# A change to a kernel

A Trainium2 kernel in raw Bass. Each change is traced through the code before it is run; then its result is given, and at the end why.

## The inputs

From the reference program:

~~~python
D_MODEL = 1024
BATCH = 1
SEQ = 1024
DEPTH = 2
DEC_BATCH = 8
DEC_SEQ = 8
PAST_LEN = 1024
PAGE_SIZE = 128
N_A_LAYERS = DEPTH // 2
N_B_LAYERS = DEPTH - N_A_LAYERS
N_HEADS = 16
HEAD_DIM = D_MODEL // N_HEADS
CONV_WIDTH = 3
D_FF = -(-8 * D_MODEL // (3 * 256)) * 256
PLE_DIM = 256
Q_BLOCK = 128
EPS = 1e-6
FORGET_BIAS_INIT = 3.0
kernel_name = "yoco_shortconv_forgetting_attn_step"
_drawn_inputs = setup_inputs
def setup_inputs(seed: int = 0) -> dict:
    key = jax.random.key(seed)
    ks = jax.random.split(key, 28)
    n_pages = PAST_LEN // PAGE_SIZE
    n_used = DEC_BATCH * n_pages
    n_pool = n_used + n_used // 4
    def nrm(k, shape, scale):
        return jax.random.normal(k, shape, jnp.float32) * scale
    return {
        'x_prompt': nrm(ks[0], (BATCH, SEQ, D_MODEL), 1.0),
        'x_sample': nrm(ks[1], (DEC_BATCH, DEC_SEQ, D_MODEL), 1.0),
        'state_conv': nrm(ks[2], (N_A_LAYERS, DEC_BATCH, CONV_WIDTH - 1, D_MODEL), 1.0),
        'cache_k': nrm(ks[3], (n_pool, PAGE_SIZE, N_HEADS, HEAD_DIM), 1.0),
        'cache_v': nrm(ks[4], (n_pool, PAGE_SIZE, N_HEADS, HEAD_DIM), 1.0),
        'cache_logf': jax.nn.log_sigmoid(FORGET_BIAS_INIT + nrm(ks[5], (n_pool, PAGE_SIZE, N_HEADS), 1.0)),
        'page_table': jax.random.permutation(ks[6], n_pool)[:n_used].reshape(DEC_BATCH, n_pages).astype(jnp.int32),
        'p_prompt': nrm(ks[7], (DEPTH, BATCH, SEQ, PLE_DIM), 1.0),
        'p_sample': nrm(ks[8], (DEPTH, DEC_BATCH, DEC_SEQ, PLE_DIM), 1.0),
        'norm_g': 1.0 + nrm(ks[9], (DEPTH, 4, D_MODEL), 0.02),
        'w_in': nrm(ks[10], (N_A_LAYERS, D_MODEL, 3 * D_MODEL), D_MODEL ** -0.5),
        'w_conv': nrm(ks[11], (N_A_LAYERS, CONV_WIDTH, D_MODEL), CONV_WIDTH ** -0.5),
        'w_out': nrm(ks[12], (N_A_LAYERS, D_MODEL, D_MODEL), D_MODEL ** -0.5),
        'g_kv': 1.0 + nrm(ks[13], (D_MODEL,), 0.02),
        'w_k': nrm(ks[14], (D_MODEL, D_MODEL), D_MODEL ** -0.5),
        'w_v': nrm(ks[15], (D_MODEL, D_MODEL), D_MODEL ** -0.5),
        'w_f': nrm(ks[16], (D_MODEL, N_HEADS), D_MODEL ** -0.5),
        'b_f': FORGET_BIAS_INIT + nrm(ks[17], (N_HEADS,), 0.1),
        'w_q': nrm(ks[18], (N_B_LAYERS, D_MODEL, D_MODEL), D_MODEL ** -0.5),
        'w_o': nrm(ks[19], (N_B_LAYERS, D_MODEL, D_MODEL), D_MODEL ** -0.5),
        'w_gate': nrm(ks[20], (DEPTH, D_MODEL, D_FF), D_MODEL ** -0.5),
        'w_up': nrm(ks[21], (DEPTH, D_MODEL, D_FF), D_MODEL ** -0.5),
        'w_down': nrm(ks[22], (DEPTH, D_FF, D_MODEL), D_FF ** -0.5),
        'w_ple': nrm(ks[23], (DEPTH, PLE_DIM, D_MODEL), PLE_DIM ** -0.5),
        'w_ple_gate': nrm(ks[24], (DEPTH, D_MODEL, D_MODEL), D_MODEL ** -0.5),
    }
def setup_inputs(seed=0):
    import zlib
    import numpy as np
    out = dict(_drawn_inputs(seed))
    spreads = {}
    factors = {'g_kv': 2.74}
    for name, (base, spread) in spreads.items():
        noise = np.random.default_rng([zlib.crc32(name.encode()), seed]).standard_normal(out[name].shape)
        drawn = base * np.exp(spread * noise) if base else spread * noise
        out[name] = __import__('jax').numpy.asarray(drawn.astype(out[name].dtype))
    for name, factor in factors.items():
        out[name] = (out[name] * factor).astype(out[name].dtype)
    return out
~~~

## The kernel

This version passes the check below. Parts that the changes do not touch are left out, as marked.

~~~python
from contextlib import ExitStack
import concourse.bass as bass
from concourse import mybir
F32 = mybir.dt.float32
F32R = mybir.dt.float32r
I32 = mybir.dt.int32
ALU = mybir.AluOpType
ACT = mybir.ActivationFunctionType
AX_X = mybir.AxisListType.X
ds = bass.ds
P = 128
D = 1024
C = D // P
SEQ = 1024
NB, NQ = 8, 8
NS = NB * NQ
T = SEQ + NS
H, DH = 16, 64
# ... lines 19 to 25 left out
NT = len(TILES)
TOKB = [(128 * i, 128) for i in range(8)] + [(SEQ, NS)]
NTB = len(TOKB)
# ... lines 29 to 31 left out
SLAB0, BLK0 = {}, {}
_s = _b = 0
for _name, _ns, _nb in STAGES:
    SLAB0[_name], BLK0[_name] = _s, _b
    _s, _b = _s + _ns, _b + _nb
SLABS, BLKS = _s, _b
RAWS = 2
HLS = 2
# ... lines 40 to 48 left out
ROW_G, ROW_KV, ROW_CONV, ROW_STATE, NVEC = 0, 8, 9, 12, 28
REG = C * T * 4
B0 = 16640
A_H, A_XH, A_XL, A_Y, A_G = (B0 + i * REG for i in range(5))
A_RAW = B0 + 5 * REG
A_WH = A_RAW + RAWS * 4096
A_WL = A_WH + HLS * 4096
A_STG = A_WL + HLS * 4096
A_MISC = A_STG + 8192
def trunk(nc, ins, outs):
# ... lines 59 to 63 left out
    kT_dram = nc.dram_tensor("kT_scratch", [D, T], F32).ap()
    fsum_dram = nc.dram_tensor("fsum_scratch", [2, H, SEQ], F32R).ap()
    def sb(name, shape, dt, off):
        return nc.alloc_sbuf_tensor_at(name, shape, dt, offset=off)
# ... lines 68 to 72 left out
    vT = sb("vT", [P, C, T], F32, A_Y)
    qo = sb("qo", [P, C, T], F32, A_G)
# ... lines 75 to 114 left out
    ident = misc("ident", [P, P])
# ... lines 116 to 124 left out
    lf = misc("lf", [P, NTB, H])
    bf = misc("bf", [H, 1])
    ptab = misc("ptab", [1, NB * NPG], I32)
    segm = misc("segm", [H, NS])
    one16 = misc("one16", [H, 1])
    fsum_new = misc("fsum_new", [H, NS])
    conv_rows = sb("conv_rows", [2 + 2 * NB, D], F32, A_STG)
    fz = sb("fz", [H, T], F32, A_G + 6 * T * 4)
    flog = sb("flog", [H, T], F32, A_G + 7 * T * 4)
    k_raw = sb("k_raw", [P, SEQ], F32, A_RAW + 4096)
    q_raw = sb("q_raw", [P, SEQ], F32, A_WH + 4096)
    k_hh = [sb(f"k_hh{i}", [P, SEQ], F32R, A_XH + 16384 * i) for i in range(2)]
# ... lines 137 to 153 stand in the diff
    sprob = sb("sprob", [P, NK + NS], F32, A_Y)
    o_rows = sb("o_rows", [P, 2 * P], F32, A_WL + 4096)
    sstat = sb("sstat", [P, 8], F32, A_Y + 4704)
    kpage = [sb(f"kpage{i}", [P, D], F32, A_Y + 4736 + 4096 * i) for i in range(4)]
    k_newT = sb("k_newT", [P, C, NS], F32, A_Y + 21120)
    lf_page = sb("lf_page", [P, NPG, H], F32, A_Y + 23168)
    nexpand = sb("nexpand", [H, P], F32, A_Y + 23680)
    qsel = sb("qsel", [NQ, P], F32, A_Y + 24192)
# ... lines 162 to 171 left out
    with ExitStack() as ctx:
        psum = ctx.enter_context(nc.psum_tensor("psum", [P, 8, 512], F32))
        def sem(name):
            return ctx.enter_context(nc.semaphore(name))
        def acc(b, t):
            return psum[:, 3 * (b % 2) + t, 0:TILES[t][1]]
        raw_landed = [sem(f"raw_landed{i}") for i in range(RAWS)]
        hi_ready = sem("hi_ready")
        lo_ready = sem("lo_ready")
        slab_used = sem("slab_used")
        acc_ready = sem("acc_ready")
        acc_free = sem("acc_free")
        consts = sem("consts")
# ... lines 185 to 189 left out
        rows_stored = [sem(f"rows_stored{i}") for i in range(2)]
# ... lines 191 to 207 left out
        kT_stored = sem("kT_stored")
        wf_landed, wf_hi_s, wf_lo_s = sem("wf_landed"), sem("wf_hi_s"), sem("wf_lo_s")
        f_acc, f_z = sem("f_acc"), sem("f_z")
        f_act, f_step = sem("f_act"), sem("f_step")
        f_stored = sem("f_stored")
        f_tr = sem("f_tr")
# ... lines 214 to 226 stand in the diff
        vpage_landed = [sem(f"vpage_landed{i}") for i in range(NPG)]
        lfpage_landed = sem("lfpage_landed")
        qbd_zero, qbd_ready = sem("qbd_zero"), sem("qbd_ready")
# ... lines 230 to 236 left out
        passed = sem("passed")
        block = ctx.enter_context(nc.Block())
        TR_X, TR_K, TR_V, TR_Y = 0, NTB, 2 * NTB, 3 * NTB
        ROWS0 = {TR_K: 0, TR_V: NTB - 8, TR_Y: NTB + 1}
        QBS = (7, 6, 1, 0, 5, 4, 3, 2)
        NI = len(QBS)
        NITEMS, NPAIRS = NI * H, NI * H // 2
        NG, HEADG = [], 0
# ... lines 245 to 254 left out
        def s_view(i):
            nk = (QBS[i % NI] + 1) * P
            b = S_AT[i % NI]
            return psum[:, b, 0:nk] if nk <= 512 else psum[:, b:b + 2, :].rearrange("p a b -> p (a b)")[:, 0:nk]
        def groups(i):
            nb = QBS[i % NI] + 1
            g = HEADG * (i // NI) + NG[i % NI]
# ... lines 262 to 271 stand in the diff
            if isinstance(b, int) and b == 0:
                return 13, 7, 6
            return b * 21 + 10, b * 11 + 5, b * 10 + 5
# ... lines 275 to 279 left out
        def _(sp):
            def cols(w, c0, n=P, k=C):
                return w[:, ds(c0, n)].rearrange("(k p) n -> p k n", p=P)
            def load(n, slot, src, k, width):
                if isinstance(n, int) and n < RAWS:
                    pass
                else:
                    sp.wait_ge(lo_ready, n + 1)
                sp.dma_start(raw[slot][:, :].rearrange("p (k n) -> p k n", k=k), src)\
                    .then_inc(raw_landed[slot], 16)
            def plain(name, w, skip=0, take=C):
                for m in range(skip, take):
                    load(SLAB0[name] + m, m % 2, cols(w, m * P), C, P)
# ... lines 293 to 317 left out
            def ple(layer):
                rows = w_ple[layer].rearrange("(k p) n -> p k n", p=P)
                for u in range(2):
                    load(SLAB0[f"pp{layer}"] + u, u, rows[:, :, u * 512:(u + 1) * 512], 2, 512)
                plain(f"pg{layer}", w_ple_gate[layer])
            ffn("ffn0", 0)
            ple(0)
            plain("k", w_k)
            plain("q", w_q[0])
            plain("v", w_v)
# ... lines 328 to 333 stand in the diff
                for pg in range(NPG):
                    sp.wait_ge(kpage_used, b * NPG + (pg + 1))
                    page = sp.value_load(ptab[0:1, ds(b * NPG + pg, 1)], min_val=0, max_val=POOL - 1)
                    sp.dma_start(kpage[pg % 4][:, :], k_pages[ds(page, 1)].rearrange("o t d -> (o t) d"))\
                        .then_inc(kpage_landed[pg % 4], 16)
            sp.wait_ge(so_taken, 4 * NB)
            plain("o", w_o[0], 1)
# ... lines 341 to 343 left out
        def _(pool):
            def mask(t, pattern, base, cm, op=ALU.is_ge, fill=MASKED):
                pool.affine_select(out=t, in_=t, compare_op=op, fill=fill, base=base, pattern=pattern,
                                   channel_multiplier=cm).then_inc(consts, 1)
            for tb, (t0, n) in enumerate(TOKB):
                dst = x_nat[:, tb, :] if tb < 8 else xs_nat[:, :]
                src = x_prompt[0, t0:t0 + n, :] if tb < 8 else x_sample.rearrange("b t d -> (b t) d")
                if tb == 3:
                    for r0, n_, s in ((ROW_G, 8, norm_g.rearrange("l k d -> (l k) d")),
# ... lines 353 to 355 left out
                        pool.dma_start(vec_nat[r0:r0 + n_, :], s).then_inc(vec_landed, 16)
                pool.dma_start(dst, src).then_inc(x_landed[tb], 16)
                if tb == 0:
                    pool.memset(ident[:, :], 0.0).then_inc(consts, 1)
                    pool.memset(ones[:, :], 1.0).then_inc(consts, 1)
                    pool.memset(eps_c[:, :], EPS).then_inc(consts, 1)
                    pool.wait_ge(consts, 3)
# ... lines 363 to 369 left out
            def ffn(layer, y_free):
                pool.wait_ge(rb_used, y_free)
                pool.memset(y[:, :, :], 0.0).then_inc(y_zero, 1)
                pool.wait_ge(acc_ready, NT * (BLK0[f"pp{layer}"] - C))
# ... lines 374 to 378 left out
            def store_rows(tr0, prompt, sample):
                for tb, (t0, n) in enumerate(TOKB):
# ... lines 381 to 384 left out
                    pool.dma_start(dst, rows_out[r % 2][0:n, :]).then_inc(rows_stored[r % 2], 16)
            pool.wait_ge(acc_free, ACCS + NT * (BLK0["k"] + 8))
            pool.dma_start(kT_dram.rearrange("(c p) t -> p c t", p=P), y[:, :, :]).then_inc(kT_stored, 16)
            pool.wait_ge(f_step, 2)
            pool.dma_start(logf_prompt[0].rearrange("(b p) h -> p b h", p=P), lf[:, 0:8, :])\
                .then_inc(f_stored, 16)
            pool.dma_start(logf_sample.rearrange("b t h -> (b t) h"), lf[P - NS:P, 8, :]).then_inc(f_stored, 16)
            store_rows(TR_K, k_prompt[0].rearrange("t h d -> t (h d)"), k_sample.rearrange("b t h d -> (b t) (h d)"))
            pool.wait_ge(wf_lo_s, 1)
            pool.memset(causal[:, :], 0.0).then_inc(consts, 1)
            pool.wait_ge(consts, 5)
            mask(causal[:, :], [[-1, P]], 0, 1)
            pool.wait_ge(f_step, 7)
# ... lines 398 to 437 stand in the diff
                if tb < 8:
                    pool.dma_start(v_prompt[0, t0:t0 + n].rearrange("t h d -> t (h d)"), v_keys[:, tb, :])\
                        .then_inc(v_stored, 16)
                else:
                    pool.dma_start(v_sample.rearrange("b t h d -> (b t) (h d)"), rows_out[NTB % 2][0:n, :])\
                        .then_inc(rows_stored[NTB % 2], 16)
            v_pages = cache_v.rearrange("n t h d -> n t (h d)")
            def load_lf(b):
                for pg in range(NPG):
                    page = pool.value_load(ptab[0:1, ds(b * NPG + pg, 1)], min_val=0, max_val=POOL - 1)
                    pool.dma_start(lf_page[:, pg, :], cache_logf[ds(page, 1)].rearrange("o t h -> (o t) h"))\
                        .then_inc(lfpage_landed, 16)
            def load_v(b):
                for pg in range(NPG):
                    pool.wait_ge(spv_done, b * (NPG + 1) + (pg + 1))
# ... lines 453 to 458 stand in the diff
            pool.wait_ge(consts, 9)
            mask(nexpand[:, :], [[1, H], [0, NQ]], 0, -1, ALU.not_equal, -1.0)
            mask(qsel[:, :], [[0, H], [1, NQ]], 0, -1, ALU.not_equal, 1.0)
            mask(wmask[:, :], [[1, 120]], -56, 0)
            pool.wait_ge(consts, 12)
            mask(wmask[:, :], [[-1, 120]], 56, 1)
            for r in range(2):
                pool.wait_ge(rows_stored[r], 16 * 5)
            for i in range(2):
                pool.memset(qdiag[i][:, :, :], 0.0).then_inc(qbd_zero, 1)
            pool.dma_start(k_newT[:, :, :], kT_dram[:, SEQ:T].rearrange("(c p) t -> p c t", p=P))\
                .then_inc(new_landed, 16)
# ... lines 471 to 483 stand in the diff
            with pool.Fori(0, NB - 1) as b:
                pool.wait_ge(cum_ready, b + 1)
                pool.sem_inc(passed, 1)
# ... lines 487 to 491 left out
            pool.wait_ge(rows_stored[0], 16 * (NTB + 1))
            pool.wait_ge(rows_stored[1], 16 * NTB)
# ... lines 494 to 496 left out
        def _(act_e):
            A = nc.scalar.activation
            def hi(n2, slot, gain=None):
                act_e.wait_ge(raw_landed[slot], n2 * 16 + 16)
                act_e.wait_ge(slab_used, n2 * 2 + (slot + 1))
                if gain is None:
                    A(w_hi[slot][:, :], raw[slot][:, :], ACT.Copy).then_inc(hi_ready, 1)
# ... lines 504 to 508 left out
            def hi_run(n, count, gain=None):
                for j in range(n, n + count):
                    hi(j // 2, j % 2, gain)
# ... lines 512 to 627 left out
            def ple(layer):
# ... lines 629 to 640 left out
                for m in range(C):
# ... lines 642 to 644 left out
                    for t, (t0, n) in enumerate(TILES):
                        q = (layer * C + m) * NT + t
                        act_e.wait_ge(acc_ready, NT * (b0 + 2 * m + 1) + t + 1)
                        if q >= NT:
                            act_e.wait_ge(ple_added, q + 1 - NT)
                        A(act[:, t0:t0 + n], acc(b0 + 2 * m + 1, t), ACT.Sigmoid).then_inc(ple_sig, 1)
# ... lines 651 to 664 left out
            hi_run(SLAB0["q"], 1, ROW_G + 4)
            act_e.wait_ge(f_z, NT)
            A(flog[:, :], fz[:, :], ACT.Abs).then_inc(f_act, 1)
            act_e.wait_ge(f_act, 1)
            A(flog[:, :], flog[:, :], ACT.Exp, scale=-1.0).then_inc(f_act, 1)
            act_e.wait_ge(f_act, 2)
            A(flog[:, :], flog[:, :], ACT.Ln, bias=ones[0:H, :]).then_inc(f_act, 1)
            for m in range(C):
# ... lines 673 to 698 stand in the diff
                        act_e.wait_ge(pt_ready, g + 1)
                        if i >= 4:
# ... lines 701 to 719 stand in the diff
                act_e.wait_ge(st_ready, count)
                A(kT[pg // 4][:, 0:4, (pg % 4) * P:(pg % 4 + 1) * P],
                  psum[:, 4, :].rearrange("p (c t) -> p c t", c=4), ACT.Copy).then_inc(st_act, 1)
            def sample_exps(b, par):
                act_e.wait_ge(ss_max, b + 1)
                A(sprob[:, 0:NK], psum[:, 2 * par:2 * par + 2, :].rearrange("p a b -> p (a b)"), ACT.Exp,
                  bias=sstat[:, 2:3], accum_out=sstat[:, 3:4]).then_inc(ss_exp, 1)
                A(sprob[:, NK:NK + NS], psum[:, 6, 0:NS], ACT.Exp,
                  bias=sstat[:, 2:3], accum_out=sstat[:, 4:5]).then_inc(ss_exp, 1)
            def sample_probT(b, count):
                act_e.wait_ge(spv_done, b * (NPG + 1) + NPG + 1)
                act_e.wait_ge(st_ready, count + 1)
                A(sprobT[:, 0:4, :], psum[:, 4, :].rearrange("p (c t) -> p c t", c=4), ACT.Copy).then_inc(st_act, 1)
                act_e.wait_ge(st_ready, count + 3)
                A(sprobT[0:NS, 8, :], psum[0:NS, 4, 0:P], ACT.Copy).then_inc(st_act, 1)
            def out_back(b):
                act_e.wait_ge(so_tr, b + 1)
                cols = ds(b * NQ + SEQ, NQ)
                for i in range(2):
                    A(qo_pairs(0, DH, i, cols), po_pairs(0, DH, i), ACT.Copy).then_inc(so_taken, 1)
            def next_in(b, count):
# ... lines 741 to 743 left out
                A(lf_pageT[:, 0:512], psum[0:H, 4, :], ACT.Copy).then_inc(st_act, 1)
# ... lines 745 to 782 left out
        def _(dve):
# ... lines 784 to 786 left out
            def lo(n2, slot, gain=None):
# ... lines 788 to 791 left out
                else:
                    for c in range(C):
                        part = slice(c * P, (c + 1) * P)
# ... lines 795 to 873 left out
            with dve.Fori(0, C // 2) as i:
                for u in range(2):
                    m = i * 2 + u
                    mm = ds(m, 1)
# ... lines 878 to 882 left out
                    def after(k):
# ... lines 884 to 935 left out
            def plain(name, dst, gain_next, scale=None, gain=None, squares=None, after=None, two=False):
                n0, b0 = SLAB0[name], BLK0[name]
                for m in range(C):
                    if two and m == 0:
                        pass
                    elif m < C - 1:
                        lo_run(n0 + m + 1, 1, gain)
                    elif gain_next != "none":
                        lo_run(n0 + m + 1, 1, gain_next)
                    for t, (t0, n) in enumerate(TILES):
                        tile_ready(b0 if two and m < 2 else b0 + m, t, t == NT - 1, two and m < 2,
                                   1 if two and m == 1 else 0)
                        if scale is None:
                            V.tensor_copy(dst[:, m, t0:t0 + n], acc(b0 + m, t)).then_inc(acc_free, 1)
                        else:
                            V.tensor_scalar(dst[:, m, t0:t0 + n], acc(b0 + m, t), scale, None, ALU.mult)\
                                .then_inc(acc_free, 1)
                    if squares and m > 1:
                        add_squares(squares, m - 1)
                    if after:
                        after(m)
                if squares:
                    add_squares(squares, C - 1)
# ... lines 959 to 1060 left out
            for t, (t0, n) in enumerate(TILES):
                dve.wait_ge(f_acc, t + 1)
                V.tensor_scalar(fz[:, t0:t0 + n], psum[0:H, 6 + t % 2, 0:n], bf[:, 0:1], None, ALU.add).then_inc(f_z, 1)
            dve.wait_ge(f_act, 3)
            V.scalar_tensor_tensor(flog[:, :], fz[:, :], 0.0, flog[:, :], ALU.min, ALU.subtract)\
                .then_inc(f_step, 1)
            def key_row(m):
                if m == 0:
                    dve.wait_ge(f_tr, 1)
                    V.tensor_copy(lf[:, :, :], psum[:, 6, 0:NTB * H].rearrange("p (b n) -> p b n", b=NTB))\
                        .then_inc(f_step, 1)
                row(TR_K, m, 7)
            plain("q", qo, ROW_KV, scale=SCALE, gain=ROW_G + 4, after=key_row)
            row(TR_K, 8, 7)
            V.memset(segm[:, :], 1.0).then_inc(f_step, 1)
            V.memset(one16[:, :], 1.0).then_inc(f_step, 1)
# ... lines 1077 to 1097 stand in the diff
                V.reduce_max(nmx[:, i % 4:i % 4 + 1], s_view(i), AX_X, negate=True).then_inc(s_max, 1)
            def take_probT(i):
                for g, kb, nb in groups(i):
                    if g % 2:
                        dve.wait_ge(pt_ready, g + 1)
                        if i >= 4:
# ... lines 1104 to 1133 stand in the diff
                dve.wait_ge(st_ready, count)
                dve.sem_inc(kpage_used, 1)
                V.tensor_copy(kT[pg // 4][:, 4:8, (pg % 4) * P:(pg % 4 + 1) * P],
                              psum[:, 5, :].rearrange("p (c t) -> p c t", c=4)).then_inc(st_dve, 1)
            def queries(b, par):
                cols = ds(b * NQ + SEQ, NQ)
                qd = qdiag[par][:, :, :].rearrange("p (j i) n -> p j i n", i=2)
                for i in range(2):
                    copy(qd[0:DH, :, i, 16 * i:16 * i + NQ], qo_pairs(0, DH, i, cols)).then_inc(qbd_ready, 1)
                    copy(qd[DH:P, :, i, 16 * i + NQ:16 * i + 2 * NQ], qo_pairs(DH, P, i, cols)).then_inc(qbd_ready, 1)
            def sample_max(b, par):
# ... lines 1145 to 1147 left out
                V.reduce_max(sstat[:, 1:2], psum[:, 6, 0:NS], AX_X, negate=True).then_inc(sp_step, 1)
                dve.wait_ge(sp_step, b * 4 + 2)
                V.tensor_tensor(sstat[:, 2:3], sstat[:, 0:1], sstat[:, 1:2], ALU.min).then_inc(ss_max, 1)
            def row_sums(b):
                dve.wait_ge(ss_exp, b * 2 + 4)
                V.tensor_tensor(sstat[:, 5:6], sstat[:, 3:4], sstat[:, 4:5], ALU.add).then_inc(sp_step, 1)
                dve.wait_ge(sp_step, b * 4 + 3)
                V.reciprocal(sstat[:, 6:7], sstat[:, 5:6]).then_inc(sp_step, 1)
            def sample_out(b, count):
# ... lines 1157 to 1160 left out
                V.tensor_scalar(o_rows[:, :], psum[:, 7, 0:2 * P], sstat[:, 6:7], None, ALU.mult).then_inc(so_rows, 1)
            def out_back(b):
                dve.wait_ge(so_tr, b + 1)
                cols = ds(b * NQ + SEQ, NQ)
                for i in range(2):
                    copy(qo_pairs(DH, P, i, cols), po_pairs(DH, P, i)).then_inc(so_taken, 1)
# ... lines 1167 to 1227 left out
        def _(pe):
            M = nc.tensor.matmul
# ... lines 1230 to 1233 left out
            def slab(n, slot):
                pe.wait_ge(lo_ready, n + (RAWS + 1))
            def tile_in_parts(blocks, xh, xl, xs0, t):
# ... lines 1237 to 1244 left out
                for out, slot in blocks:
# ... lines 1246 to 1248 left out
                    ins.then_inc(acc_ready, 1)
# ... lines 1250 to 1255 left out
            def block8(blk, par, slot, xh, xl, xs0=None):
                for t, (t0, n) in enumerate(TILES):
# ... lines 1258 to 1263 left out
                        ins = three(acc(par, t), w_hi[slot][:, k], w_lo[slot][:, k],
                                    xh[:, c, t0:t0 + n], xl[:, c, t0:t0 + n], c == 0, c == C - 1)
                    ins.then_inc(acc_ready, 1)
# ... lines 1267 to 1274 stand in the diff
                    for half in range(2):
                        for c in range(4):
                            ins = src_of(tb, t0, n, half, c, 2 * (g % 3) + half)
                        ins.then_inc(tr_ready, 1)
            def norm(name, seq):
                all_ones = ones[:, 0:1].broadcast_to([P, P])
                for k, (kind, t) in enumerate(seq):
# ... lines 1282 to 1286 left out
                    if kind == "post" or name == "n_kv":
                        pe.wait_ge(psq_added, 7 * PQ[name] + 7)
                        M(out, all_ones, SSUM[name][:, t0:t0 + n], start=True, stop=True).then_inc(post_sum, 1)
                        continue
                    for j in range(4):
# ... lines 1292 to 1294 left out
                        M(out, all_ones, sqp[q % 2][:, 1, 0:n], start=False, stop=j == 3).then_inc(sq_used, 1)
            pe.sem_inc(sq_used, 2)
            pe.wait_ge(consts, 4)
# ... lines 1298 to 1317 left out
            def plain(name, xh, xl, xs0=None, after=None, two=False, start=0):
                if two:
                    first_two(SLAB0[name], BLK0[name], xh, xl, xs0)
                for m in range(2 if two else start, C):
                    slab(SLAB0[name] + m, m % 2)
                    block8(BLK0[name] + m, m, m % 2, xh, xl, xs0)
                    if after:
                        after(m)
# ... lines 1326 to 1425 left out
            def key_row(tb):
                g, (t0, n) = TR_K + tb, TOKB[tb]
                if tb == 0:
                    pe.wait_ge(f_step, 1)
# ... lines 1430 to 1432 left out
                    ins.then_inc(f_tr, 1)
                    pe.wait_ge(f_step, 2)
# ... lines 1435 to 1438 left out
                        ins = out_of(y)(tb, t0, n, half, c, 6 + half)
                    ins.then_inc(tr_ready, 1)
            pe.wait_ge(acc_free, ACCS + NT * (BLK0["k"] + 8))
# ... lines 1442 to 1447 stand in the diff
                pe.wait_ge(tr_dve, TR_V)
                for tb in range(8):
                    ins = nc.tensor.transpose(psum[0:H, 6 + tb // 4, (tb % 4) * P:(tb % 4 + 1) * P], lf[:, tb, :],
                                              ident[:, :])
                    if tb % 4 == 3:
# ... lines 1453 to 1463 stand in the diff
                if i % NI == 0:
                    pe.wait_ge(aug_landed[hh], 32 * (g // 2 + 1))
                    pe.wait_ge(low_split, 2 * g + 2)
                if i >= S_BACK[i % NI]:
                    pe.wait_ge(exp_done, i - S_BACK[i % NI] + 1)
                qs = slice(qb * P, (qb + 1) * P)
                for part in range((qb + 4) // 4):
# ... lines 1471 to 1474 left out
                    M(out, q_hl[hh][:, qs], k_hh[hh][:, k0:k1], start=True, stop=False)
                    M(out, q_high[hh][:, qs], k_low[hh][:, k0:k1], start=False, stop=not diag)
                    if diag:
                        M(psum[:, b + part, k1 - k0 - P:k1 - k0], ident_r[:, :], causal_r[:, :], start=False,
                          stop=True).then_inc(s_ready, 1)
            def transpose_probs(i):
                pe.wait_ge(exp_done, i + 1)
# ... lines 1482 to 1509 stand in the diff
                if i + 2 < NITEMS:
                    scores(i + 2)
# ... lines 1512 to 1518 stand in the diff
            pe.wait_ge(pt_dve, HEADG * H // 2)
            pe.wait_ge(o_taken, NPAIRS)
            pe.wait_ge(consts, 13)
            pe.wait_ge(new_landed, 32)
            def page(b, pg, na, nv):
                pe.wait_ge(kpage_landed[pg % 4], b * 32 + 16 * (pg // 4 + 1))
                for half in range(2):
                    pe.wait_ge((st_act, st_dve)[half], (na, nv)[half] + 1)
                    for c in range(4):
                        f0 = (4 * half + c) * P
                        ins = nc.tensor.transpose(psum[:, 4 + half, c * P:(c + 1) * P], kpage[pg % 4][:, f0:f0 + P],
                                                  ident[:, :])
# ... lines 1531 to 1651 left out
    arrays, ins, outs = {}, [], []
# ... lines 1653 to 1661 left out
~~~

## The check

Each version is built for the chip and then run in the instruction-level simulator with its race detector on. The run must end, and the outputs must be finite and agree with the reference within bounds. A version can fail by a data race, a semaphore race, a deadlock, NaN or inf, wrong values, a read of memory that it has not written, or a refusal by the build. The simulator fills memory that was never written with NaN and refuses most reads of bytes that still belong to an earlier tile.

## Change 1, to the kernel above

~~~diff
--- before.py
+++ after.py
@@ -137,17 +137,17 @@
     k_low = [sb(f"k_low{i}", [DH + 4, SEQ], F32R, A_XH + 16384 * i + 4096) for i in range(2)]
     q_hl = [sb(f"q_hl{i}", [P, SEQ], F32R, A_XH + 16384 * i + 8192) for i in range(2)]
     q_high = [sb(f"q_high{i}", [DH + 4, SEQ], F32R, A_XH + 16384 * i + 12288) for i in range(2)]
-    fsum = sb("fsum", [H, SEQ], F32, A_XH + 16384)
-    fsum_hi = sb("fsum_hi", [H, SEQ], F32R, A_XH + 16384 + 8192)
-    fsum_lo = sb("fsum_lo", [H, SEQ], F32R, A_XH + 16384 + 4096)
+    fsum = sb("fsum", [H, SEQ], F32, A_STG)
+    fsum_hi = sb("fsum_hi", [H, SEQ], F32R, A_STG + 4096)
+    fsum_lo = sb("fsum_lo", [H, SEQ], F32R, A_STG)
     prob = [sb(f"prob{i}", [P, SEQ], F32, A_Y + 4736 + 4096 * i) for i in range(2)]
     probT = [sb(f"probT{i}", [P, 8, P], F32, off) for i, off in
              enumerate((A_Y, A_Y + 12928, A_Y + 17024, A_Y + 29792))]
     v_keys = sb("v_keys", [P, 8, D], F32, A_XL)
     nmx = sb("nmx", [P, 8], F32, A_Y + 4608)
-    rsum = sb("rsum", [P, 8], F32, A_Y + 4640)
-    rinv = sb("rinv", [P, 4, 1], F32, A_Y + 4672)
-    rinv_row = sb("rinv_row", [P, P], F32, A_Y + 4096)
+    rsum = sb("rsum", [P, 2 * 8], F32, A_Y + 4096)
+    rinv = sb("rinv", [P, 2 * 8, 1], F32, A_Y + 4160)
+    rinv_row = sb("rinv_row", [P, 512], F32, A_XL + 32768)
     NK = NPG * PAGE
     kT = [sb(f"kT{i}", [P, C, 512], F32, A_XH + 16384 * i) for i in range(2)]
     v_page = sb("v_page", [P, NPG, D], F32, A_XL)
@@ -214,13 +214,13 @@
         fs_stored = sem("fs_stored")
         v_stored = sem("v_stored")
         aug_one, mask_ready = sem("aug_one"), sem("mask_ready")
-        head_landed = sem("head_landed")
+        head_landed, head_raw_landed = sem("head_landed"), sem("head_raw_landed")
         aug_landed = [sem(f"aug_landed{i}") for i in range(2)]
         low_split = sem("low_split")
         s_ready, s_max, exp_done = sem("s_ready"), sem("s_max"), sem("exp_done")
         pt_ready, pt_act, pt_dve = sem("pt_ready"), sem("pt_act"), sem("pt_dve")
         pv_done, rinv_s, o_taken = sem("pv_done"), sem("rinv_s"), sem("o_taken")
-        rinv_row_ready = sem("rinv_row_ready")
+        rinv_spread, rinv_row_ready = sem("rinv_spread"), sem("rinv_row_ready")
         tab_landed = sem("tab_landed")
         new_landed = sem("new_landed")
         kpage_landed = [sem(f"kpage_landed{i}") for i in range(4)]
@@ -262,10 +262,8 @@
             return [(g, 0, nb)] if nb <= 4 else [(g, 0, 4), (g + 1, 4, nb - 4)]
         def groups_through(i):
             return groups(i)[-1][0] + 1
-        def o_view(u):
-            return psum[DH * u:DH * u + DH, 7, 0:P]
-        def rinv_view(u):
-            return psum[DH * u:DH * u + DH, 7, P:2 * P]
+        def o_view(u, qb):
+            return psum[DH * u:DH * u + DH, 7, P * (qb // 2):P * (qb // 2) + P]
         def ready(blk, t, two=False, second=0):
             return blk * NT + (2 * t + second + 1 if two else second * NT + t + 1)
         def st_before(b):
@@ -328,6 +326,14 @@
             plain("o", w_o[0], 0, 1)
             sp.dma_start(ptab[:, :], page_table.rearrange("(o b) n -> o (b n)", o=1)).then_inc(tab_landed, 16)
             sp.wait_ge(tab_landed, 16)
+            sp.wait_ge(acc_ready, NT * (BLK0["v"] + 8))
+            sp.wait_ge(kT_stored, 16)
+            for g in range(H):
+                hh, mm = g % 2, g // 2
+                if g:
+                    sp.wait_ge(low_split, 2 * g)
+                sp.dma_start(k_raw[0:DH, :], kT_dram[DH * g:DH * g + DH, 0:SEQ]).then_inc(head_raw_landed, 16)
+                sp.dma_start(q_raw[DH:P, :], qo[DH * hh:DH * hh + DH, mm, 0:SEQ]).then_inc(head_raw_landed, 16)
             sp.wait_ge(pv_done, NPAIRS)
             k_pages = cache_k.rearrange("n t h d -> n t (h d)")
             with sp.Fori(0, NB) as b:
@@ -398,40 +404,40 @@
             pool.dma_start(fsum_dram[0], fsum_hi[:, :]).then_inc(fs_stored, 16)
             pool.dma_start(fsum_dram[1], fsum_lo[:, :]).then_inc(fs_stored, 16)
             pool.wait_ge(kT_stored, 16)
-            pool.wait_ge(aug_one, 5)
-            def load_head(hp, hh):
-                keys = kT_dram[ds(hp * P + DH * hh, DH), 0:SEQ]
-                queries = qo[DH * hh:DH * hh + DH, ds(hp, 1), 0:SEQ].rearrange("p o t -> p (o t)")
-                pool.dma_start(k_raw[0:DH, :], keys).then_inc(head_landed, 16)
-                pool.dma_start(q_raw[DH:P, :], queries).then_inc(head_landed, 16)
+            pool.wait_ge(acc_ready, NT * (BLK0["v"] + 8))
+            def load_head(g):
+                hh, mm = g % 2, g // 2
+                keys = kT_dram[DH * g:DH * g + DH, 0:SEQ]
+                queries = qo[DH * hh:DH * hh + DH, mm, 0:SEQ]
+                if g > 1:
+                    pool.wait_ge(s_ready, NI * (g - 1))
                 for half in range(2):
                     part = slice(DH * half, DH * half + DH)
                     pool.dma_start(k_hh[hh][part, :], keys).then_inc(head_landed, 16)
                     pool.dma_start(q_hl[hh][part, :], queries).then_inc(head_landed, 16)
                 pool.dma_start(q_high[hh][0:DH, :], queries).then_inc(head_landed, 16)
-            def low_parts(hp, hh):
-                pool.wait_ge(head_landed, hp * 224 + 112 * (hh + 1))
-                pool.sem_inc(passed, 1)
+            def load_rows(g):
+                for t, r in ((k_low, DH), (q_high, DH + 2)):
+                    pool.dma_start(t[g % 2][r:r + 2, :], fsum_dram[:, g, :]).then_inc(aug_landed[g % 2], 16)
+            def low_parts(g):
+                hh = g % 2
+                pool.wait_ge(head_raw_landed, 32 * (g + 1))
+                pool.wait_ge(head_landed, 80 * (g + 1))
                 nc.gpsimd.tensor_tensor(k_low[hh][0:DH, :], k_raw[0:DH, :], k_hh[hh][0:DH, :].bitcast(F32), ALU.subtract)\
                     .then_inc(low_split, 1)
-                pool.wait_ge(low_split, hp * 4 + (2 * hh + 1))
-                pool.sem_inc(passed, 1)
+                pool.wait_ge(low_split, 2 * g + 1)
                 nc.gpsimd.tensor_tensor(q_hl[hh][DH:P, :], q_raw[DH:P, :], q_hl[hh][DH:P, :].bitcast(F32), ALU.subtract)\
                     .then_inc(low_split, 1)
-            def load_rows(hp, hh):
-                for t, r in ((k_low, DH), (q_high, DH + 2)):
-                    pool.dma_start(t[hh][r:r + 2, :], fsum_dram[:, ds(hp * 2 + hh, 1), :]
-                                   .rearrange("a o t -> a (o t)")).then_inc(aug_landed[hh], 16)
-            load_head(0, 0)
+                pool.wait_ge(low_split, 2 * g + 2)
+            load_head(0)
+            load_head(1)
+            pool.wait_ge(consts, 6)
+            pool.wait_ge(aug_one, 5)
             pool.wait_ge(fs_stored, 32)
-            load_rows(0, 0)
-            load_rows(0, 1)
-            pool.wait_ge(consts, 6)
-            low_parts(0, 0)
-            pool.wait_ge(low_split, 2)
-            load_head(0, 1)
-            low_parts(0, 1)
-            pool.wait_ge(low_split, 4)
+            load_rows(0)
+            load_rows(1)
+            low_parts(0)
+            low_parts(1)
             for tb, (t0, n) in enumerate(TOKB):
                 pool.wait_ge(tr_act, TR_V + tb + 1)
                 pool.wait_ge(tr_dve, TR_V + tb + 1)
@@ -453,6 +459,9 @@
                     page = pool.value_load(ptab[0:1, ds(b * NPG + pg, 1)], min_val=0, max_val=POOL - 1)
                     pool.dma_start(v_page[:, pg, :], v_pages[ds(page, 1)].rearrange("o t d -> (o t) d"))\
                         .then_inc(vpage_landed[pg], 16)
+            load_head(2)
+            load_rows(2)
+            low_parts(2)
             pool.memset(nexpand[:, :], 0.0).then_inc(consts, 1)
             pool.memset(qsel[:, :], 0.0).then_inc(consts, 1)
             pool.memset(wmask[:, :], 0.0).then_inc(consts, 1)
@@ -471,13 +480,11 @@
             pool.dma_start(v_new[:, :], v_sample.rearrange("b t h d -> (b t) (h d)")).then_inc(new_landed, 16)
             pool.wait_ge(tab_landed, 16)
             load_lf(0)
-            with pool.Fori(1, H // 2) as hp:
-                for hh in range(2):
-                    pool.wait_ge(low_split, hp * 4 + 2 * hh)
-                    pool.wait_ge(s_ready, hp * 16 + (8 * hh - 8))
-                    load_head(hp, hh)
-                    load_rows(hp, hh)
-                    low_parts(hp, hh)
+            pool.wait_ge(qbd_zero, 2)
+            for g in range(3, H):
+                load_head(g)
+                load_rows(g)
+                low_parts(g)
             pool.wait_ge(pv_done, NPAIRS)
             pool.wait_ge(pt_ready, HEADG * H)
             pool.wait_ge(v_stored, 16 * 8)
@@ -673,26 +680,30 @@
                 hi_run(SLAB0["q"] + m + 1, 1, ROW_G + 4 if m < C - 1 else ROW_KV)
                 row(TR_K, m, 6)
             row(TR_K, 8, 6)
-            hi_run(SLAB0["v"] + 1, 7, ROW_KV)
+            hi_run(SLAB0["v"] + 1, 3, ROW_KV)
+            act_e.wait_ge(f_step, 6)
+            act_e.wait_ge(rows_stored[1], 16 * 4)
+            A(fsum_hi[:, :], fsum[:, :], ACT.Copy).then_inc(f_act, 1)
+            hi_run(SLAB0["v"] + 4, 4, ROW_KV)
             hi_run(SLAB0["o"], 1)
             act_e.wait_ge(acc_free, ACCS + NT * (BLK0["v"] + 8))
             act_e.wait_ge(aug_one, 1)
             for hh in range(2):
                 A(k_low[hh][DH:DH + 4, :], k_raw[DH:DH + 4, :], ACT.Copy).then_inc(aug_one, 1)
                 A(q_high[hh][DH:DH + 4, :], k_raw[DH:DH + 4, :], ACT.Copy, scale=-1.0).then_inc(aug_one, 1)
-            act_e.wait_ge(f_step, 6)
-            A(fsum_hi[:, :], fsum[:, :], ACT.Copy).then_inc(f_act, 1)
             act_e.wait_ge(consts, 6)
             A(causal_r[:, :], causal[:, :], ACT.Copy).then_inc(mask_ready, 1)
             A(ident_r[:, :], ident[:, :], ACT.Copy).then_inc(mask_ready, 1)
             for tb in range(NTB):
+                if tb == 8:
+                    act_e.wait_ge(fs_stored, 32)
                 row(TR_V, tb)
             def exps(i):
                 act_e.wait_ge(s_max, i + 1)
                 if i >= 2:
                     act_e.wait_ge(pt_ready, groups_through(i - 2))
                 A(prob[i % 2][:, 0:(QBS[i % NI] + 1) * P], s_view(i), ACT.Exp, bias=nmx[:, i % 4:i % 4 + 1],
-                  accum_out=rsum[:, i % 4:i % 4 + 1]).then_inc(exp_done, 1)
+                  accum_out=rsum[:, i % 16:i % 16 + 1]).then_inc(exp_done, 1)
             def take_probT(i):
                 for g, kb, nb in groups(i):
                     if g % 2 == 0:
@@ -701,19 +712,19 @@
                             act_e.wait_ge(pv_done, i // 2 - 1)
                         A(probT[i % 4][:, kb:kb + nb, :], psum[:, 5, 0:nb * P].rearrange("p (c t) -> p c t", c=nb),
                           ACT.Copy).then_inc(pt_act, 1)
-            def take_rinv(p):
-                act_e.wait_ge(pv_done, p + 1)
-                if p:
-                    act_e.wait_ge(o_taken, p)
-                A(rinv_row[:, :], psum[:, 7, P:2 * P], ACT.Copy).then_inc(rinv_row_ready, 1)
+            def take_rinv(g):
+                act_e.wait_ge(rinv_spread, g + 1)
+                if g:
+                    act_e.wait_ge(o_taken, g)
+                A(rinv_row[:, :], psum[:, 5, :], ACT.Copy).then_inc(rinv_row_ready, 1)
             exps(0)
             for i in range(NITEMS):
                 if i + 1 < NITEMS:
                     exps(i + 1)
                 take_probT(i)
-                if i % 2 and i > 1:
-                    take_rinv(i // 2 - 1)
-            take_rinv(NPAIRS - 1)
+                if i % NI == 0 and i:
+                    take_rinv(i // NI - 1)
+            take_rinv(H - 1)
             act_e.sem_inc(st_act, 1 + 2)
             act_e.sem_inc(ss_exp, 2)
             def page_half(pg, count):
@@ -1077,21 +1088,27 @@
             dve.wait_ge(f_step, 4)
             V.memset(segm[:, :].rearrange("p (b t) -> p b t", b=NB)[:, :, 0:1], 0.0).then_inc(f_step, 1)
             dve.wait_ge(kT_stored, 16)
-            plain("v", vT, None, gain=ROW_KV)
-            dve.wait_ge(f_tr, 3)
-            dve.wait_ge(f_step, 5)
-            V.tensor_tensor_scan(fsum[:, :], one16[:, :].broadcast_to([H, SEQ]),
-                                 psum[0:H, 6:8, :].rearrange("p a b -> p (a b)"), 0.0,
-                                 ALU.mult, ALU.add).then_inc(f_step, 1)
-            dve.wait_ge(f_step, 6)
-            V.memset(k_raw[DH:DH + 4, :], 1.0).then_inc(aug_one, 1)
-            dve.wait_ge(f_act, 4)
-            V.tensor_tensor(fsum_lo[:, :], fsum[:, :], fsum_hi[:, :].bitcast(F32), ALU.subtract)\
-                .then_inc(f_step, 1)
-            dve.wait_ge(f_tr, 4)
-            V.tensor_tensor_scan(fsum_new[:, :], segm[:, :], psum[0:H, 5, P - NS:P], 0.0, ALU.mult, ALU.add)\
-                .then_inc(f_step, 1)
+            def forget_sums(m):
+                if m == 1:
+                    dve.wait_ge(f_tr, 3)
+                    dve.wait_ge(f_step, 5)
+                    dve.wait_ge(rows_stored[0], 16 * 5)
+                    V.tensor_tensor_scan(fsum[:, :], one16[:, :].broadcast_to([H, SEQ]),
+                                         psum[0:H, 6:8, :].rearrange("p a b -> p (a b)"), 0.0,
+                                         ALU.mult, ALU.add).then_inc(f_step, 1)
+                elif m == 4:
+                    dve.wait_ge(f_act, 4)
+                    V.tensor_tensor(fsum_lo[:, :], fsum[:, :], fsum_hi[:, :].bitcast(F32), ALU.subtract)\
+                        .then_inc(f_step, 1)
+                    dve.wait_ge(f_tr, 4)
+                    V.tensor_tensor_scan(fsum_new[:, :], segm[:, :], psum[0:H, 6, P - NS:P], 0.0, ALU.mult, ALU.add)\
+                        .then_inc(f_step, 1)
+                elif m == 6:
+                    V.memset(k_raw[DH:DH + 4, :], 1.0).then_inc(aug_one, 1)
+            plain("v", vT, None, gain=ROW_KV, after=forget_sums)
             for tb in range(NTB):
+                if tb == 8:
+                    dve.wait_ge(fs_stored, 32)
                 row(TR_V, tb)
             def maxes(i):
                 dve.wait_ge(s_ready, i + 1)
@@ -1104,30 +1121,30 @@
                             dve.wait_ge(pv_done, i // 2 - 1)
                         V.tensor_copy(probT[i % 4][:, kb:kb + nb, :],
                                       psum[:, 6, 0:nb * P].rearrange("p (c t) -> p c t", c=nb)).then_inc(pt_dve, 1)
-            def inverse(p):
-                dve.wait_ge(exp_done, 2 * p + 2)
-                c = 2 * (p % 2)
-                V.reciprocal(rinv[:, c:c + 2, 0], rsum[:, c:c + 2]).then_inc(rinv_s, 1)
-            def normed(p):
-                dve.wait_ge(rinv_row_ready, p + 1)
-                head = 2 * p // NI
-                r0 = DH * (head % 2)
+            def inverse(g):
+                dve.wait_ge(exp_done, NI * (g + 1))
+                c = NI * (g % 2)
+                V.reciprocal(rinv[:, c:c + NI, 0], rsum[:, c:c + NI]).then_inc(rinv_s, 1)
+            def normed(g):
+                dve.wait_ge(pv_done, NI // 2 * (g + 1))
+                dve.wait_ge(rinv_row_ready, g + 1)
+                r0 = DH * (g % 2)
                 for u in range(2):
-                    qb = QBS[(2 * p + u) % NI]
-                    ins = V.tensor_tensor(qo[r0:r0 + DH, head // 2, qb * P:qb * P + P], o_view(u),
-                                          rinv_row[DH * u:DH * u + DH, :], ALU.mult)
+                    ins = V.tensor_tensor(qo[r0:r0 + DH, g // 2, 0:SEQ].rearrange("p (j i n) -> p j i n", j=4, i=2)[:, :, 1 - u, :],
+                                          psum[DH * u:DH * u + DH, 7, :].rearrange("p (j n) -> p j n", j=4),
+                                          rinv_row[DH * u:DH * u + DH, :].rearrange("p (j n) -> p j n", j=4), ALU.mult)
                 ins.then_inc(o_taken, 1)
             maxes(0)
             maxes(1)
             for i in range(NITEMS):
                 if i + 2 < NITEMS:
                     maxes(i + 2)
+                if i % NI == 1 and i > 1:
+                    normed(i // NI - 1)
                 take_probT(i)
-                if i % 2 and i > 1:
-                    normed(i // 2 - 1)
-                if i % 2:
-                    inverse(i // 2)
-            normed(NPAIRS - 1)
+                if i % NI == NI - 1:
+                    inverse(i // NI)
+            normed(H - 1)
             dve.sem_inc(st_dve, 1 + 1)
             dve.sem_inc(kpage_used, 4)
             def page_half(pg, count):
@@ -1267,8 +1284,6 @@
             def transposes_in(tr0, src_of):
                 for tb, (t0, n) in enumerate(TOKB):
                     g = tr0 + tb
-                    if g == TR_V + 2:
-                        pe.wait_ge(f_step, 8)
                     if g >= 3:
                         pe.wait_ge(tr_act, g - 2)
                         pe.wait_ge(tr_dve, g - 2)
@@ -1442,6 +1457,9 @@
             plain("q", xs_hi, xs_lo, after=key_row)
             key_row(8)
             def forget_rows(m):
+                if m == 3:
+                    pe.wait_ge(f_step, 6)
+                    nc.tensor.transpose(psum[0:H, 6, 0:P], lf[:, 8, :], ident[:, :]).then_inc(f_tr, 1)
                 if m:
                     return
                 pe.wait_ge(tr_act, TR_V)
@@ -1453,11 +1471,11 @@
                         ins.then_inc(f_tr, 1)
             plain("v", xs_hi, xs_lo, after=forget_rows)
             pe.wait_ge(acc_free, ACCS + NT * (BLK0["v"] + 8))
-            nc.tensor.transpose(psum[0:H, 5, 0:P], lf[:, 8, :], ident[:, :]).then_inc(f_tr, 1)
             transposes_in(TR_V, out_of(vT))
             pe.wait_ge(tr_act, TR_Y)
             pe.wait_ge(tr_dve, TR_Y)
             pe.wait_ge(mask_ready, 2)
+            pe.wait_ge(f_step, 8)
             def scores(i):
                 g, qb = i // NI, QBS[i % NI]
                 hh, b = g % 2, S_AT[i % NI]
@@ -1482,28 +1500,35 @@
                 for g, kb, nb in groups(i):
                     if g >= 2:
                         pe.wait_ge((pt_act, pt_dve)[g % 2], g // 2)
+                    if i % NI == 1 and i > 1 and g % 2 == 0:
+                        pe.wait_ge(rinv_row_ready, i // NI)
                     for c in range(nb):
                         ins = nc.tensor.transpose(psum[:, 5 + g % 2, c * P:(c + 1) * P],
                                                   prob[i % 2][:, (kb + c) * P:(kb + c + 1) * P], ident[:, :])
                     ins.then_inc(pt_ready, 1)
             def outputs(p):
                 head = 2 * p // NI
-                if p >= 1:
-                    pe.wait_ge(o_taken, p)
+                if p % (NI // 2) == 0 and p:
+                    pe.wait_ge(o_taken, head)
                 through = groups_through(2 * p + 1)
                 pe.wait_ge(pt_act, (through + 1) // 2)
                 pe.wait_ge(pt_dve, through // 2)
-                nb = [QBS[(2 * p + u) % NI] + 1 for u in range(2)]
-                for c in range(nb[0]):
+                qb = [QBS[(2 * p + u) % NI] for u in range(2)]
+                for c in range(qb[0] + 1):
                     for u in range(2):
-                        if c < nb[u]:
-                            M(o_view(u), v_keys[:, c, DH * head:DH * head + DH], probT[(2 * p + u) % 4][:, c, :],
-                              start=c == 0, stop=c == nb[u] - 1)
-                pe.wait_ge(rinv_s, p + 1)
-                for u in range(2):
-                    ins = M(rinv_view(u), rinv[:, 2 * (p % 2) + u, :].broadcast_to([P, DH]), ident[:, :],
-                            start=True, stop=True)
+                        if c <= qb[u]:
+                            ins = M(o_view(u, qb[u]), v_keys[:, c, DH * head:DH * head + DH], probT[(2 * p + u) % 4][:, c, :],
+                                    start=c == 0, stop=c == qb[u])
                 ins.then_inc(pv_done, 1)
+            def spread(g):
+                pe.wait_ge(rinv_s, g + 1)
+                pe.wait_ge(pt_act, HEADG // 2 * (g + 1) + (1 if g < H - 1 else 0))
+                for k in range(0, NI, 2):
+                    for u in range(2):
+                        qb = QBS[k + u]
+                        ins = M(psum[DH * u:DH * u + DH, 5, P * (qb // 2):P * (qb // 2) + P],
+                                rinv[:, NI * (g % 2) + k + u, :].broadcast_to([P, DH]), ident[:, :], start=True, stop=True)
+                ins.then_inc(rinv_spread, 1)
             scores(0)
             scores(1)
             for i in range(NITEMS):
@@ -1512,7 +1537,10 @@
                 transpose_probs(i)
                 if i % 2 == 0 and i:
                     outputs(i // 2 - 1)
+                if i % NI == 0 and i:
+                    spread(i // NI - 1)
             outputs(NPAIRS - 1)
+            spread(H - 1)
             pe.sem_inc(st_ready, 3)
             pe.sem_inc(spv_done, NPG + 1)
             pe.wait_ge(pt_act, HEADG * H // 2)
~~~

### Trace

1. The hunks, in order.
- SBUF: `fsum` and `fsum_lo` move to A_STG and `fsum_hi` to A_STG+4096. `rsum` and `rinv` grow to 16 columns. `rinv_row` grows to 512 columns at A_XL+32768.
- Semaphores: `head_raw_landed` and `rinv_spread` are new.
- Views: `o_view(u, qb)` spreads over bank 7, and `rinv_view` goes.
- SP loads `k_raw` and `q_raw` for 16 heads.
- Pool: `load_head`, `load_rows` and `low_parts` are unrolled, with heads 0 and 1 loaded together and head 2 early.
- ACT: the `fsum_hi` copy moves between v slabs, and `take_rinv` runs per head from bank 5.
- DVE: `forget_sums` runs inside v, and `inverse` and `normed` run per head.
- PE: the lf transpose moves to bank 6 at m == 3. `outputs` changes and `spread` is new.

2. Do the staging aliases collide? `rows_out[r % 2]` holds the K rows. `ROWS0[TR_K]` is 0, so slot 0 is stored 5 times and slot 1 4 times. DVE waits `rows_stored[0], 16 * 5` and ACT waits `rows_stored[1], 16 * 4`, which are those totals. The exact `rows_out` offset is left out. V row 8 has r = 1+8 = 9, slot 1, and both copy engines first wait `fs_stored, 32`. `fsum_lo` over `fsum` is elementwise in place in fp32. No fault shows here.

3. Does the moved forget-sum chain cycle?
- DVE after(1) waits f_tr 3 (PE m=0) and f_step 5, then makes f_step 6.
- ACT has done hi for v+1 to v+3, waits f_step 6, and makes f_act 4.
- PE after m=3 waits f_step 6, transposes into bank 6, and makes f_tr 4.
- DVE after(4) waits f_act 4 and f_tr 4, and makes f_step 7 and 8.
- DVE at m=3 needs hi of v+4, which ACT issues after f_act 4, and f_step 6 came earlier.

There is no cycle. Accumulators use banks 0 to 5, so banks 6 and 7 are free.

4. Is `k_raw[DH:DH + 4, :]` set too early? It lies in raw[1]. The last slab there is v+7, whose `lo_run` DVE issues at the start of m=6. That lo follows ACT's hi, and `after(6)` comes later on DVE. SP writes only partitions 0 to 63, after `acc_ready, NT * (BLK0["v"] + 8)`. The same wait frees w_hi[1] for `q_raw`.

5. Raw loads per head: SP puts 32 on `head_raw_landed` and waits `low_split, 2 * g` before the next head. Pool waits `32 * (g + 1)`. Only one head is in flight, so each wait has one meaning.

6. Can `head_landed` be met by the wrong DMAs? `load_head(g)` starts two DMAs for each of two halves plus one for `q_high`: 5 × 16 = 80. Pool issues `load_head(0)` and then `load_head(1)`. For g = 1, `if g > 1` gives no wait. Ten DMAs, worth 160, are now in flight on one semaphore.

The waits in between are consts 6, aug_one 5 and fs_stored 32, and none speaks of head 0's loads. Then `low_parts(0)` waits `head_landed, 80 * (g + 1)` = 80. The Trainium skill (DMA: Bandwidth & Descriptors) says each DMA's 16 engines finish independently, and that later DMAs sharing a semaphore can fill the count of an earlier one.

So 80 can be reached with, say, 79 from head 0 and 1 from head 1. `tensor_tensor(k_low[0]...)` would then read `k_hh[0]` while a share is still landing. Being on the same Pool queue does not order completion.

7. Was that ambiguity in the version before? There `load_head(0, 0)` put up 112, `low_parts(0, 0)` waited for 112, and `load_head(0, 1)` came only after `low_split` 2. Every threshold was the full total issued. Some other semaphores of the kernel are split where several loads are in flight: `x_landed[tb]`, `aug_landed[i]`, `vpage_landed[pg]`. For g ≥ 2, `low_parts(g - 1)` has consumed 80g before `load_head(g)` is issued, so the ambiguity is confined to g = 0.

8. Head 2 onwards: `load_head(2)` waits s_ready 8, which is all of head 0's scores. PE needs nothing from Pool to reach that beyond heads 0 and 1. `aug_landed[0]` then rises from 32 to 64, and PE waits 64 for g = 2. Head 15 waits s_ready 112, heads 0 to 13. This closes.

9. Bank 5 sharing. Groups per head are 2,2,1,1,2,2,1,1 = 12. At i=8 the groups are 12 and 13. `spread(0)` waits pt_act 6+1 = 7, so even group 12 is taken. Group 14 at i=9 waits `rinv_row_ready` 1, which ACT gives after `take_probT(8)`. DVE's `normed(0)` at i=9 needs pv_done 4 (`outputs(3)` at i=8) and rinv_row_ready 1. `outputs(4)` waits o_taken 1. The last spread waits pt_act 96 = 12×16/2. No cycle.

10. Layout of the outputs: the pairs are (7,6), (1,0), (5,4), (3,2), so u=0 is always odd and `1 - u` selects i=1. The column `qb // 2` matches j. A start flag in bank 7 clears only bits, and earlier pairs are complete. The two u groups lie in different quadrants, so their start flags do not clear each other. `rinv_row` occupies A_XL+32768 to 34816, exactly after `v_keys` and up to A_Y. Some buffers' placements are left out, so another tenant there cannot be judged.

11. Totals after the loops. `normed` increments `o_taken` once per head, so it ends at 16. PE's unchanged line after the attention is `pe.wait_ge(o_taken, NPAIRS)`, with NPAIRS = 8·16//2 = 64. In the version before, `normed` ran once per pair and gave 64. No printed line adds the other 48. DVE lines 1167 to 1227 are left out, but they fed nothing the old count needed. PE would stop there, and the sample pages with it.

12. Weighing. Two faults stand. The wait for 80 on `head_landed`, with both heads' loads outstanding, is in the program order of every run and is met before the first score. The `o_taken` hang is equally firm, but it is reached only after all 128 items. With the race detector on, the wait that head 1's increments can help meet should be reported first. If the detector took DMAs of one queue as ordered, the hang would be the result instead. The forecast is a semaphore race, with deadlock as the alternative.

Verdict before the run: it fails with a semaphore race (chance of passing: 2 in 100).

### Result

The version failed with a data race.

~~~text
RaceCondition: Single-core race (core 0)
WRITE(k_raw_114) without proper synchronization with prior op READ(raw1_57) which is DVE instruction #1290, but this WRITE is only synchronized with DVE instructions through #1286.
Prior Instruction I-6467 : DVE TensorScalarPtr wait:S[hi_ready]>=132 out=[dt.float32r@w_lo1_61_set:[[1024, 128], [1, 128]]] in=[dt.float32@raw1_57_set:[[1024, 128], [1, 128]], dt.float32@vecT_94_set+8:[[224, 128], [1, 1]], dt.float32@w_hi1_59_set:[[1024, 128], [1, 128]]] op0=AluOpType.mult reverse0=False op1=AluOpType.subtract reverse1=False apply_transpose=False is_tensor_scalar_addr=False is_scalar_tensor_tensor=True is_tensor_tensor_scan=False negate_second_output=False 
Current Instruction I-6482 : DVE Memset out=[dt.float32@k_raw_114_set+65536:[[1024, 4], [1, 1024]]] mode=Const constant=1065353216  update:S[aug_one]++1
~~~

## Trying a fix

`V.memset(k_raw[DH:DH + 4, :], 1.0)` overwrites raw[1] before a completed read of it is shown. The prior READ, DVE #1290, is the first part of slab v+7's lo: `lo_run` issues it at the start of m=6. Waits cover DVE only through #1286. The m=6 tile waits go back to PE's `slab`, which asked for v+6's lo, not v+7's. The change set this off by moving the memset into `forget_sums` at m == 6; queue order, on which step 4 relied, is no completion. A repair must wait for v+7's lo; by `slab`'s count that is `SLAB0["v"] + 7 + RAWS + 1`. Waiting in place keeps the early memset. Unproven completion also stands in step 6, so `head_landed` is split by parity; step 11's stale total becomes H.

~~~diff
--- before.py
+++ after.py
@@ -215,5 +215,6 @@
         v_stored = sem("v_stored")
         aug_one, mask_ready = sem("aug_one"), sem("mask_ready")
-        head_landed, head_raw_landed = sem("head_landed"), sem("head_raw_landed")
+        head_landed = [sem(f"head_landed{i}") for i in range(2)]
+        head_raw_landed = sem("head_raw_landed")
         aug_landed = [sem(f"aug_landed{i}") for i in range(2)]
         low_split = sem("low_split")
@@ -414,7 +415,7 @@
                 for half in range(2):
                     part = slice(DH * half, DH * half + DH)
-                    pool.dma_start(k_hh[hh][part, :], keys).then_inc(head_landed, 16)
-                    pool.dma_start(q_hl[hh][part, :], queries).then_inc(head_landed, 16)
-                pool.dma_start(q_high[hh][0:DH, :], queries).then_inc(head_landed, 16)
+                    pool.dma_start(k_hh[hh][part, :], keys).then_inc(head_landed[hh], 16)
+                    pool.dma_start(q_hl[hh][part, :], queries).then_inc(head_landed[hh], 16)
+                pool.dma_start(q_high[hh][0:DH, :], queries).then_inc(head_landed[hh], 16)
             def load_rows(g):
                 for t, r in ((k_low, DH), (q_high, DH + 2)):
@@ -423,5 +424,5 @@
                 hh = g % 2
                 pool.wait_ge(head_raw_landed, 32 * (g + 1))
-                pool.wait_ge(head_landed, 80 * (g + 1))
+                pool.wait_ge(head_landed[hh], 80 * (g // 2 + 1))
                 nc.gpsimd.tensor_tensor(k_low[hh][0:DH, :], k_raw[0:DH, :], k_hh[hh][0:DH, :].bitcast(F32), ALU.subtract)\
                     .then_inc(low_split, 1)
@@ -1105,4 +1106,5 @@
                         .then_inc(f_step, 1)
                 elif m == 6:
+                    dve.wait_ge(lo_ready, SLAB0["v"] + 7 + RAWS + 1)
                     V.memset(k_raw[DH:DH + 4, :], 1.0).then_inc(aug_one, 1)
             plain("v", vT, None, gain=ROW_KV, after=forget_sums)
@@ -1546,5 +1548,5 @@
             pe.wait_ge(pt_act, HEADG * H // 2)
             pe.wait_ge(pt_dve, HEADG * H // 2)
-            pe.wait_ge(o_taken, NPAIRS)
+            pe.wait_ge(o_taken, H)
             pe.wait_ge(consts, 13)
             pe.wait_ge(new_landed, 32)
~~~

The added wait names v+7's lo, which DVE has already issued, so it orders the memset and cannot block itself. Each `head_landed` semaphore now holds one head's 80 at a time, since `low_parts(g)` consumes it before `load_head(g + 2)`. `normed` gives 16 increments, matching H. The remaining risk is left-out code: another user of `o_taken` or `head_landed`, or a tenant of A_XL+32768 under the larger `rinv_row`. A pass is likelier than not. Chance of passing: 80 in 100.

The patched version passed the check.

The run confirms that the five edits together pass the check; the patched version was not run on a chip. The wait on `lo_ready` cures the reported fault: it puts a completed read before the memset and keeps the memset at m == 6. No part of the change is given up. The `head_landed` and `o_taken` edits rest on the code, as no run tested either alone.

## Why change 1 failed

The deciding rule comes from the message: the checker wants proper synchronization, a wait or an explicit drain, even between a DVE read and a later DVE write of the same bytes. Before the change, the memset directly followed `dve.wait_ge(f_step, 6)`, on a scan issued after all of v's slabs.

On a chip, harm is unlikely (not run). The Trainium skill calls VectorE's queue strict FIFO and measured that one intervening DVE op removes even a same-engine read-after-write hazard. Here three copies stand between a read and a later write. That this covers write-after-read is an inference.

The trace in hindsight. The false step is 4. It found the right memset, slab and slot, then closed on "`after(6)` comes later on DVE". Looking for a wait on the memset's path would have shown none that reaches past block 6's. The old place also came after the copies of block 7, whose accumulation needs slab v+7. The change moved the scan to m == 1 and the memset to m == 6, and so dropped both protections.

Step 12's ranking falls too, since the memset runs inside v, and Pool's `aug_one, 5` counts it before `low_parts(0)` waits for 80. Its two other faults were not run separately, and both are changed in the patched version. For step 6, head 1's increments are ordered neither after the wait for 80 nor after head 0's, so they can fill its count; each parity now has its own semaphore. For step 11, PE now waits for the 16 increments that `normed` gives.

To carry over. When a write to an aliased buffer moves earlier on the engine that also reads the old tenant, find the semaphore wait or explicit drain that covers the last such read. Include slabs prefetched one trip ahead, because later issue on DVE does not satisfy this race detector.
